# A change to a kernel

A Trainium2 kernel in Tile. Each change is traced through the code before it is run; then its result is given, and at the end why.

## The inputs

From the reference program:

~~~python
D_MODEL = 1024
BATCH = 1
SEQ = 256
DEPTH = 2
HEAD_DIM = 64
HEADS_PER_GROUP = D_MODEL // (2 * HEAD_DIM)
ATTN_GROUPS = ((128, 1), (512, 4), (2048, 16))
N_GROUPS = len(ATTN_GROUPS)
N_ATTN_HEADS = N_GROUPS * HEADS_PER_GROUP
GROUP_WIDTH = HEADS_PER_GROUP * HEAD_DIM
ATTN_OUT = GROUP_WIDTH
BLOCK = 128
REL_BUCKETS = 32
REL_MAX_DIST = 2048
NEG = -1e30
SSM_WIDTH = D_MODEL // 2
SSM_GROUP = 16
SSM_GROUPS = SSM_WIDTH // SSM_GROUP
SSM_STATE = 64
DT_MIN = 1e-3
DT_MAX = 1e-1
D_FF = 2816
QKV_COLS = 3 * N_GROUPS * GROUP_WIDTH
IN_COLS = QKV_COLS + SSM_WIDTH + 2 * D_MODEL
N_MOD = 9
EPS = 1e-6
kernel_name = "hybrid_dilated_attn_s5_macaron_adaln"
_drawn_inputs = setup_inputs
def setup_inputs(seed: int = 0) -> dict:
    key = jax.random.key(seed)
    ks = jax.random.split(key, 26)
    f32 = jnp.float32
    def nrm(k, shape, scale):
        return jax.random.normal(k, shape, f32) * scale
    G, P = SSM_GROUPS, SSM_STATE
    return {
        'x': nrm(ks[0], (BATCH, SEQ, D_MODEL), 1.0),
        'c': nrm(ks[1], (BATCH, D_MODEL), 1.0),
        'w_ada': nrm(ks[2], (DEPTH, D_MODEL, N_MOD * D_MODEL), 0.5 * D_MODEL ** -0.5),
        'b_ada': nrm(ks[3], (DEPTH, N_MOD * D_MODEL), 0.02),
        'norm_ffn1': 1.0 + nrm(ks[4], (DEPTH, D_MODEL), 0.05),
        'w_ffn1_in': nrm(ks[5], (DEPTH, D_MODEL, 2 * D_FF), D_MODEL ** -0.5),
        'w_ffn1_out': nrm(ks[6], (DEPTH, D_FF, D_MODEL), D_FF ** -0.5),
        'norm_mix': 1.0 + nrm(ks[7], (DEPTH, D_MODEL), 0.05),
        'w_in': nrm(ks[8], (DEPTH, D_MODEL, IN_COLS), D_MODEL ** -0.5),
        'rel_bias': nrm(ks[9], (REL_BUCKETS, N_ATTN_HEADS), 0.5),
        'lam_re': -0.5 + nrm(ks[10], (DEPTH, G, P), 0.01),
        'lam_im': jnp.tile(math.pi * jnp.arange(P, dtype=f32), (DEPTH, G, 1)),
        'log_dt': jax.random.uniform(ks[11], (DEPTH, G), f32, math.log(DT_MIN), math.log(DT_MAX)),
        'b_re': nrm(ks[12], (DEPTH, G, P, SSM_GROUP), (2 * SSM_GROUP) ** -0.5),
        'b_im': nrm(ks[13], (DEPTH, G, P, SSM_GROUP), (2 * SSM_GROUP) ** -0.5),
        'c_re': nrm(ks[14], (DEPTH, G, SSM_GROUP, P), SSM_STATE ** -0.5),
        'c_im': nrm(ks[15], (DEPTH, G, SSM_GROUP, P), SSM_STATE ** -0.5),
        'd_skip': nrm(ks[16], (DEPTH, G, SSM_GROUP), 1.0),
        'w_glu': nrm(ks[17], (DEPTH, SSM_WIDTH, 2 * D_MODEL), SSM_WIDTH ** -0.5),
        'w_attn_proj': nrm(ks[18], (DEPTH, ATTN_OUT, D_MODEL), ATTN_OUT ** -0.5),
        'w_out': nrm(ks[19], (DEPTH, D_MODEL, D_MODEL), D_MODEL ** -0.5),
        'norm_ffn2': 1.0 + nrm(ks[20], (DEPTH, D_MODEL), 0.05),
        'w_ffn2_in': nrm(ks[21], (DEPTH, D_MODEL, 2 * D_FF), D_MODEL ** -0.5),
        'w_ffn2_out': nrm(ks[22], (DEPTH, D_FF, D_MODEL), D_FF ** -0.5),
        'final_norm': 1.0 + nrm(ks[23], (D_MODEL,), 0.05),
    }
def setup_inputs(seed=0):
    import zlib
    import numpy as np
    out = dict(_drawn_inputs(seed))
    spreads = {}
    factors = {'b_ada': 2.945,
     'norm_ffn1': 5.343,
     'norm_mix': 7.953,
     'rel_bias': 2.725,
     'lam_re': 64.0,
     'lam_im': 56.288,
     'log_dt': 64.0,
     'b_re': 64.0,
     'b_im': 64.0,
     'c_re': 64.0,
     'c_im': 64.0,
     'norm_ffn2': 5.115}
    for name, (base, spread) in spreads.items():
        noise = np.random.default_rng([zlib.crc32(name.encode()), seed]).standard_normal(out[name].shape)
        drawn = base * np.exp(spread * noise) if base else spread * noise
        out[name] = __import__('jax').numpy.asarray(drawn.astype(out[name].dtype))
    for name, factor in factors.items():
        out[name] = (out[name] * factor).astype(out[name].dtype)
    return out
~~~

## The kernel

This version passes the check below. Parts that the changes do not touch are left out, as marked.

~~~python
import math
from contextlib import ExitStack
import numpy as np
import concourse.bass as bass
import concourse.tile as tile
from concourse import mybir
from concourse._compat import with_exitstack
F32 = mybir.dt.float32
F32R = mybir.dt.float32r
I32 = mybir.dt.int32
AF = mybir.ActivationFunctionType
ALU = mybir.AluOpType
E = mybir.EngineType
PSUM = bass.MemoryType.PSUM
DRAM = bass.MemoryType.DRAM
D = 1024
S = 256
L = 2
DFF = 2816
NH = 8
NG = 3
KC = D // 128
FC = DFF // 128
EPS = 1e-6
NEG = -1e30
GROUPS = ((128, 1), (512, 4), (2048, 16))
BLOCKS = ((0, -1), (0, 0), (1, 0), (2, 0), (0, 1))
NB = len(BLOCKS)
RAW = 4
NHB = 7
M0 = 6
X0 = 12, 19, 31, 37
def spread(nw, na):
    o = []
    for i in range(nw):
        o.append("w")
        o += ["a"] * ((i + 1) * na // nw - i * na // nw)
    return o
ADA_IN = (12, None, 12, 12, None, 4)
ADA_OUT = (2, None, 1, 6, None, 0)
ADA_MIX = (None, 10, None, None, 5, None)
BOOT = 8
OPENING = "awaawwawaaaa"
GPS = 0
MIX0, MIXN = 16, 18
EARLY = 4
SOON = 100
J0 = 2, 0
J2 = 3, 1
NZ = 6
UNITS = 33, 38, 33
def plan_units():
    kinds = []
    for sub in range(3 * L):
        if sub % 3 == 1:
            kinds += ["w"] * MIX0 + spread(MIXN, ADA_MIX[sub]) + ["w"] * (38 - MIX0 - MIXN)
        else:
            n = 6
            if sub == 0:
# ... lines 60 to 62 left out
                n += BOOT // 2
            else:
                kinds += ["w"] * n
            kinds += spread(22 - n, ADA_IN[sub]) + spread(8, ADA_OUT[sub]) + ["w"] * 3
    n = {"w": 0, "a": 0}
    order = []
    for k in kinds:
        order.append((k, n[k]))
        n[k] += 1
    return order, n["w"], n["a"]
def ada_chunks(gi):
    o = [(0, 0), (0, 1)] if gi == 0 else [((gi - 1) // 3, 3 * ((gi - 1) % 3) + 2)]
    if 0 < gi < 3 * L:
        o += [(gi // 3, 3 * (gi % 3)), (gi // 3, 3 * (gi % 3) + 1)]
    return o
def permutation():
    i = np.arange(S)
    return 2 * (i % 128) + i // 128
@with_exitstack
def trunk(ctx, tc, xT, xtok, cv, par, ssmp, cst, emat, tbl, wada, wpk, bmat, cmat, out):
    nc = tc.nc
    V, A, G, T, SY = nc.vector, nc.scalar, nc.gpsimd, nc.tensor, nc.sync
    order, NW, NA = plan_units()
    base = ctx.enter_context(tc.tile_pool(name="base", bufs=1))
    ring = ctx.enter_context(tc.tile_pool(name="ring", bufs=1))
    pp = ctx.enter_context(tc.tile_pool(name="pp", bufs=8, space=PSUM))
    dr = ctx.enter_context(tc.tile_pool(name="dr", bufs=1, space=DRAM))
    tmp = ctx.enter_context(tc.tile_pool(name="tmp", bufs=2))
    def bank(name):
        return pp.tile([128, 512], F32, tag="ps", name=name)
# ... lines 93 to 96 left out
    raw = {}
    halves = {}
    inring = [0]
    for kind, i in order:
        inring.append(inring[-1] + (kind == "a" or i not in whole))
    def pump(lim=len(order)):
        while state["dma"] < lim and inring[state["dma"]] < inring[state["low"]] + RAW:
            kind, i = order[state["dma"]]
            state["dma"] += 1
            if kind == "w" and i in whole:
                t = boot.tile([128, 2048], F32, name=f"wb{i}")
                SY.dma_start(out=t, in_=wpk[i])
                raw[("w", i)] = t
                passed(("w", i))
                continue
            t = ring.tile([128, 2048], F32, tag="raw", bufs=RAW, name="raw")
            SY.dma_start(out=t, in_=(wpk if kind == "w" else wada)[i])
            raw[(kind, i)] = t
    def passed(u):
        state["done"].add(pos[u])
        while state["low"] in state["done"]:
            state["low"] += 1
    def finish(u):
        passed(u)
        pump()
    def take_ada():
        while state["ada"] >= 8 and state["low"] < len(order) and order[state["low"]][0] == "a":
            ada_unit()
    def split_one(low=None):
        if state["split"] == len(parts):
            return
        if low is None:
            low = V
            if state["gps"]:
                low = G
                state["gps"] -= 1
        i = parts[state["split"]]
        u = ("w", i // 2)
        assert u in raw, (u, state["dma"], state["low"], order[state["low"]])
        src = raw[u][:, (i % 2) * 1024:(i % 2) * 1024 + 1024]
        hi = ring.tile([128, 8, 128], F32R, tag="hi", bufs=NHB, name="whi")
        lo = ring.tile([128, 8, 128], F32R, tag="lo", bufs=NHB, name="wlo")
        A.copy(out=hi.rearrange("p a b -> p (a b)"), in_=src)
        low.tensor_sub(out=lo.rearrange("p a b -> p (a b)"), in0=src, in1=hi.rearrange("p a b -> p (a b)"))
        halves[state["split"]] = (hi, lo)
        state["split"] += 1
        if i % 2:
            finish(u)
            del raw[u]
            take_ada()
    def look():
        lim = min(state["half"] + NHB, len(parts))
        while state["split"] < lim and ("w", parts[state["split"]] // 2) in raw:
            split_one()
    def half(ahead=True):
        i = state["half"]
        if ahead:
            look()
        assert i in halves, (i, state["split"], state["dma"], state["low"], order[state["low"]])
        state["half"] += 1
        return halves.pop(i)
    def several(n):
        i = state["half"]
        state["half"] += n
        return [halves.pop(i + j) for j in range(n)]
    cur = [None, 0]
    def wtile():
        if cur[0] is None or cur[1] == 8:
            cur[0], cur[1] = half(), 0
        k = cur[1]
        cur[1] += 1
        return cur[0][0][:, k, :], cur[0][1][:, k, :]
    def mm3(ps, wh, wl, hh, hl, start, stop):
        T.matmul(ps, lhsT=wh, rhs=hl, start=start, stop=False)
        T.matmul(ps, lhsT=wh, rhs=hh, start=False, stop=False)
        T.matmul(ps, lhsT=wl, rhs=hh, start=False, stop=stop)
    cs = base.tile([128, 385], F32, name="cs")
    prm = base.tile([128, 208], F32, name="prm")
    cb = base.tile([128, D], F32, name="cb")
    xt = base.tile([128, KC, S], F32, name="xt")
    xs = [xt[:, k, :] for k in range(KC)]
    prep_ctx = ExitStack()
    prep = prep_ctx.enter_context(tc.tile_pool(name="prep", bufs=1))
    boot_ctx = ExitStack()
    boot = boot_ctx.enter_context(tc.tile_pool(name="boot", bufs=1))
    ssp = prep.tile([128, 96], F32, name="ssp")
    A.dma_start(out=cb[0:1], in_=cv)
    eb = boot.tile([33, NB, 256], F32, name="eb")
    tb = boot.tile([33, 24], F32, name="tb")
    A.dma_start(out=eb, in_=emat)
    A.dma_start(out=tb, in_=tbl)
    xk = boot.tile([128, 2, D], F32, name="xk")
    for t in range(2):
        SY.dma_start(out=xk[:, t], in_=xtok[:, t])
    SY.dma_start(out=cs[:, 0:129], in_=cst[:, 0:129])
    SY.dma_start(out=prm, in_=par)
    SY.dma_start(out=ssp, in_=ssmp)
    pump()
    ident = cs[:, 0:128]
    ones = cs[:, 128:129]
    tvec = cs[:, 129:385]
    norms = [prm[:, 8 * i:8 * i + 8] for i in range(7)]
    bada = [prm[:, 56 + 72 * l:56 + 72 * l + 72] for l in range(L)]
    dskip = prm[:, 200:208]
    one = prep.tile([1, 128], F32, name="one")
    V.memset(one, 1.0)
    cpi = base.tile([128, 2], F32, name="cpi")
    for i, v in enumerate((-0.25, math.pi / 2)):
        V.memset(cpi[:, i:i + 1], v)
    mod = {}
    agrp = {"gi": 0, "c": 0, "m": None}
    def ada_unit(between=None):
        u = ("a", state["ada"])
        state["ada"] += 1
        w = raw.pop(u)
        gi = agrp["gi"]
        if agrp["c"] == 0:
            agrp["m"] = base.tile([128, 24], F32, name="mods", tag="mods", bufs=3)
        m = agrp["m"]
        for j in range(2):
            c = agrp["c"] if gi else 8 * j + agrp["c"] // 2
            wj = w[:, D * j:D * j + D]
            V.tensor_tensor_reduce(out=wj, in0=wj, in1=cb, scale=1.0, scalar=0.0, op0=ALU.mult, op1=ALU.add,
                                   accum_out=m[:, c:c + 1])
            agrp["c"] += 1
            if between is not None and j == 0:
                between()
        finish(u)
        if gi == 0:
            if agrp["c"] == 16:
                agrp["gi"], agrp["c"] = 1, 0
            return m
        chunks = ada_chunks(gi)
        if agrp["c"] == 8 * len(chunks):
            for n, (l, j) in enumerate(chunks):
                V.tensor_add(out=m[:, 8 * n:8 * n + 8], in0=m[:, 8 * n:8 * n + 8], in1=bada[l][:, 8 * j:8 * j + 8])
            mod[gi] = m
            agrp["gi"], agrp["c"] = gi + 1, 0
    def scale_of(sc, norm):
        s = base.tile([128, 8], F32, name="nscale", tag="nscale", bufs=2)
        V.scalar_tensor_tensor(out=s, in0=sc, scalar=1.0, in1=norm, op0=ALU.add, op1=ALU.mult)
        return s
    MU, AD, SU = ALU.mult, ALU.add, ALU.subtract
    def ts(o, i, s1, op0, s2=None, op1=None):
        if op1 is None:
            V.tensor_scalar(out=o, in0=i, scalar1=s1, scalar2=None, op0=op0)
        else:
            V.tensor_scalar(out=o, in0=i, scalar1=s1, scalar2=s2, op0=op0, op1=op1)
    def tt(o, a, b, op):
        V.tensor_tensor(out=o, in0=a, in1=b, op=op)
    def stt(o, a, s, b, op0, op1):
        V.scalar_tensor_tensor(out=o, in0=a, scalar=s, in1=b, op0=op0, op1=op1)
    stat = {}
    def stat_sq(k):
        t = tmp.tile([128, S], F32, name="sq", tag="sqa" if k == 0 else "sh", bufs=1 if k == 0 else 3)
        A.activation(out=t, in_=xs[k], func=AF.Square)
        stat[k] = t
        if k == 0:
            stat["acc"] = t
    def stat_add(k):
        if k > 0:
            V.tensor_tensor(out=stat["acc"], in0=stat["acc"], in1=stat.pop(k), op=ALU.add)
    def soon(fn):
        def run(*args):
            with tc.high_priority(offset=SOON):
                return fn(*args)
        return run
    @soon
    def stat_mm(*more):
        accs = [stat["acc"], *more]
        stat["ps"] = bank("stat")
        for t in range(2):
            for n, acc in enumerate(accs):
                T.matmul(stat["ps"][:, t:t + 1], lhsT=acc[:, 128 * t:128 * t + 128], rhs=ones, start=n == 0,
                         stop=n == len(accs) - 1)
    @soon
    def rstd_start(sums=None):
        ms, mh = (tmp.tile([128, 2], F32, name=n, tag=n, bufs=1) for n in ("ms", "mh"))
        i0 = tmp.tile([128, 2], I32, name="ri", tag="ri", bufs=1)
        ts(ms, stat["ps"][:, 0:2] if sums is None else sums, 1.0 / D, MU, EPS, AD)
        ts(i0, ms.bitcast(I32), -0.5, MU, 1597463007.0, AD)
        ts(mh, ms, -0.5, MU)
        ys = [i0.bitcast(F32)[:, c:c + 1] for c in range(2)]
        for n in range(3):
            tn = [tmp.tile([128, 1], F32, name="rt", tag="rt", bufs=4) for c in range(2)]
            yn = [tmp.tile([128, 1], F32, name="rn", tag="rn", bufs=4) for c in range(2)]
# ... lines 283 to 289 left out
    def rstd_spread(ys):
        ps = bank("rstd")
        for t in range(2):
            T.matmul(ps[:, 128 * t:128 * t + 128], lhsT=ys[t].to_broadcast([128, 128]), rhs=ident,
                     start=True, stop=True)
        return ps[:, :S]
    def split_act(src, hi, lo):
        A.copy(out=hi, in_=src)
        V.tensor_sub(out=lo, in0=src, in1=hi)
    def h_tiles(r, scale, shift, hh, hl):
        def first(k):
            t = tmp.tile([128, S], F32, name="hn", tag="sh", bufs=3)
            if k % 2:
                stt(t, xs[k], scale[:, k:k + 1], r, MU, MU)
            else:
                tt(t, xs[k], r, MU)
            return t
        t = first(0)
        for k in range(KC):
            hh.append(base.tile([128, S], F32R, name=f"hh{k}", tag=f"hh{k}"))
            hl.append(base.tile([128, S], F32R, name=f"hl{k}", tag=f"hl{k}"))
            b = shift[:, k:k + 1]
            if k % 2:
                A.activation(out=hh[k], in_=t, func=AF.Identity, bias=b)
            else:
                A.activation(out=t, in_=t, func=AF.Identity, scale=scale[:, k:k + 1], bias=b)
                A.copy(out=hh[k], in_=t)
            n = first(k + 1) if k + 1 < KC else None
            if k % 2:
                stt(hl[k], t, b, hh[k], AD, SU)
            else:
                tt(hl[k], t, hh[k], SU)
            t = n
            yield
    @soon
    def add_to_x(k, ps, gate):
        V.scalar_tensor_tensor(out=xs[k], in0=ps, scalar=gate[:, k:k + 1], in1=xs[k], op0=ALU.mult, op1=ALU.add)
    NLT = L * 16
    def small(name, n=NLT, dt=F32):
        return base.tile([128, n], dt, name=name)
    MAGIC = 12582912.0
    LN2H = float(np.float32(0.693359375))
    LN2L = math.log(2.0) - 0.693359375
    def gts(o, i, s1, op0, s2=None, op1=None):
        if op1 is None:
            G.tensor_scalar(out=o, in0=i, scalar1=s1, scalar2=None, op0=op0)
        else:
            G.tensor_scalar(out=o, in0=i, scalar1=s1, scalar2=s2, op0=op0, op1=op1)
    def gtt(o, a, b, op):
        G.tensor_tensor(out=o, in0=a, in1=b, op=op)
    def gstt(o, a, s, b, op0, op1):
        t = base.tile([128, NLT], F32, name="gst", tag="gst", bufs=2)
        gts(t, a, s, op0)
        gtt(o, t, b, op1)
    def emit_exp(o, x, pool):
        n = NLT
        k = pool.tile([128, n], F32, name="e0", tag="e0")
        r = pool.tile([128, n], F32, name="e1", tag="e1")
        p = pool.tile([128, n], F32, name="e2", tag="e2")
        ki = pool.tile([128, n], I32, name="e3", tag="e3")
        k2 = pool.tile([128, n], F32, name="e4", tag="e4")
# ... lines 351 to 371 left out
    def ssm_params(pool):
        lre, lim, ldt = ssp[:, 0:32], ssp[:, 32:64], ssp[:, 64:96]
        def tl(nm):
            return pool.tile([128, NLT], F32, name=nm, tag=nm)
# ... lines 376 to 387 left out
        def trunc(v, bits):
            m, e = math.frexp(v)
            return math.ldexp(math.floor(m * 2 ** bits) / 2 ** bits, e)
# ... lines 391 to 434 left out
    wd = dr.tile([NH, NB, 256], F32, name="wd")
    tabd = [[dr.tile([128, 2, S], F32, name=f"tab{l}_{s}") for s in range(16)] for l in range(L)]
    def table_side(l, pool):
        def turns(s):
            c = 16 * l + s
            p = pool.tile([128, S], F32, name="tp", tag="tp", bufs=3)
            q = pool.tile([128, S], F32, name="tq", tag="tq", bufs=2)
            b = pool.tile([128, S], F32, name="tr", tag="tr", bufs=1)
            A.activation(out=p, in_=tvec, func=AF.Copy, scale=fhi[:, c:c + 1])
            A.activation(out=q, in_=tvec, func=AF.Copy, scale=flo[:, c:c + 1])
            gts(b, p, -0.125, AD, MAGIC, AD)
            gts(b, b, MAGIC, SU)
            gtt(p, p, b, SU)
            gtt(p, p, q, AD)
            return p
        ns = {}
        for s in range(18):
# ... lines 452 to 454 left out
            if s >= 2:
                n = ns.pop(s - 2)
                tab = pool.tile([128, 2, S], F32, name="tb", tag="tb", bufs=2)
# ... lines 458 to 462 left out
    def gate_of(sub):
        g = base.tile([128, 8], F32, name="gate", tag="gate", bufs=2)
        ts(g, mod[sub + 1][:, 0:8], 0.5, MU)
        return g
    def pre_of(sub):
        m = mod[sub]
        return scale_of(m[:, 16:24], norms[sub]), m[:, 8:16]
    def make_next(sub, pool):
        if sub == 3 * L:
            return None
        scale, shift = pre_of(sub)
        z = pool.tile([128, KC, 2, S + 2], F32R, name="z")
        sh2 = shift.unsqueeze(2).to_broadcast([128, KC, 2])
        A.copy(out=z[:, :, 0, S:S + 2], in_=sh2)
        tt(z[:, :, 1, S:S + 2], sh2, z[:, :, 0, S:S + 2], SU)
        return scale, shift, z
    def z_act(k, nx):
        def scaled():
            if nx:
                A.activation(out=nx[2][:, k, 0, :S], in_=xs[k], func=AF.Copy, scale=nx[0][:, k:k + 1])
        if k < KC - 1:
            scaled()
        stat_sq(k)
        if k == KC - 1:
            scaled()
    def z_dve(k, nx):
        stat_add(k)
        if nx:
            stt(nx[2][:, k, 1, :S], xs[k], nx[0][:, k:k + 1], nx[2][:, k, 0, :S], MU, SU)
    @soon
    def after_x(k, nx):
# ... lines 494 to 497 left out
        if k == KC - 1:
            z_act(k, nx)
            z_dve(k - 1, nx)
            if nx:
                z_dve(k, nx)
            else:
                stat_mm(stat[k])
        if not nx:
# ... lines 506 to 508 left out
    def tick():
        while side:
            if side[0] is None:
                side.pop(0)
                break
            try:
                next(side[0])
                break
            except StopIteration:
                side.pop(0)
    def first_block(nx, sj, rj):
        scale, shift, z = nx
        look()
        hs = several(4)
        pss = [bank("b1") for _ in range(4)]
        def mm(j, w, k):
            mm3(pss[j][:, :S + 2], w[0][:, k, :], w[1][:, k, :], z[:, k, 0, :], z[:, k, 1, :], k == 0, k == KC - 1)
        hh, hl = [], []
        def steps(n, splits=0):
            for _ in range(n):
                next(ht, None)
            for _ in range(splits):
                split_one()
        for j in range(4):
            for k in range(5):
                mm(j, hs[j], k)
            if j == sj:
                stat_mm()
                ys = rstd_start()
        for j in range(4):
            for k in range(5, KC):
                mm(j, hs[j], k)
            if j == rj:
                rps = rstd_spread(ys)
                rs = tmp.tile([128, S], F32, name="rs", tag="sqa", bufs=1)
                A.copy(out=rs, in_=rps)
                ht = h_tiles(rs, scale, shift, hh, hl)
                steps(3, 1)
            if j == rj + 1:
                steps(3, 1)
        steps(KC)
        for j in range(4, NZ):
            pss.append(bank("b1"))
            w = several(1)[0]
            for k in range(KC):
                mm(j, w, k)
            if j == 4:
                state["gps"] = GPS
            split_one()
        return pss, rs, hh, hl
    def first_sublayer():
        params = ssm_params(prep)
        next(params)
        cps = [bank("c") for n in range(2)]
        for n in range(2):
            T.matmul(cps[n], lhsT=one[0:1], rhs=cb[0:1, 512 * n:512 * n + 512], start=True, stop=True)
        for n in range(2):
            A.activation(out=cb[:, 512 * n:512 * n + 512], in_=cps[n], func=AF.Silu)
        vps = [bank("vps") for _ in range(0, NB, 2)]
        for b, (g, d) in enumerate(BLOCKS):
            T.matmul(vps[b // 2][:NH, b % 2 * 256:b % 2 * 256 + 256], lhsT=tb[:, NH * g:NH * g + NH], rhs=eb[:, b, :],
                     start=True, stop=True)
        sums = boot.tile([128, 2], F32, name="sums")
        for t in range(2):
            A.activation(out=xt[:, 4 * t:4 * t + 4, :].rearrange("p a b -> p (a b)"), in_=xk[:, t], func=AF.Square,
                         accum_out=sums[:, t:t + 1])
        dg = boot.tile([128, 2, 128], F32, name="dg")
        b1, sc, sh = (boot.tile([128, 8], F32, name=n) for n in ("b1", "sc", "sh"))
        def diagonal():
            ys = rstd_start(sums)
            for t in range(2):
                ts(dg[:, t], ident, ys[t], MU)
            stt(b1, bada[0][:, 8:16], 1.0, norms[0], AD, MU)
        xr = boot.tile([128, KC, S], F32, name="xr")
        xps = []
        def xr_copy(n):
            A.copy(out=xr[:, 2 * n:2 * n + 2, :].rearrange("p a b -> p (a b)"), in_=xps[n])
        v = boot.tile([NH, NB, 256], F32, name="vsb")
        hh, hl, tiles, chunks = [], [], [], 0
        pss = []
        def mm(j, k):
            T.matmul(pss[j][:, :S], lhsT=raw[("w", j // 2)][:, 1024 * (j % 2) + 128 * k:1024 * (j % 2) + 128 * k + 128],
                     rhs=xr[:, k, :], start=k == 0, stop=k == KC - 1)
        def parts_of(k):
            hh.append(base.tile([128, S], F32R, name=f"hh{k}", tag=f"hh{k}"))
            hl.append(base.tile([128, S], F32R, name=f"hl{k}", tag=f"hl{k}"))
            A.copy(out=hh[k], in_=xr[:, k, :])
            tt(hl[k], xr[:, k, :], hh[k], SU)
        for kind in OPENING:
            if kind == "w":
                tiles += [len(tiles), len(tiles) + 1]
                pss += [bank("b1") for _ in range(2)]
                for k in range(chunks):
                    for j in tiles[-2:]:
                        mm(j, k)
                continue
            k = chunks
            m = ada_unit(diagonal if k == 0 else None)
            if k == 0:
                for n in range(KC // 2):
                    xps.append(bank("xr"))
                    for j in range(2):
                        for t in range(2):
                            T.matmul(xps[n][:, S * j + 128 * t:S * j + 128 * t + 128],
                                     lhsT=xk[:, t, 128 * (2 * n + j):128 * (2 * n + j) + 128],
                                     rhs=dg[:, t], start=True, stop=True)
                xr_copy(0)
            A.activation(out=sc[:, k:k + 1], in_=m[:, 8 + k:9 + k], func=AF.Identity, scale=norms[0][:, k:k + 1],
                         bias=b1[:, k:k + 1])
            A.activation(out=sh[:, k:k + 1], in_=m[:, k:k + 1], func=AF.Identity, bias=bada[0][:, k:k + 1])
            A.activation(out=xr[:, k, :], in_=xr[:, k, :], func=AF.Identity, scale=sc[:, k:k + 1], bias=sh[:, k:k + 1])
            chunks += 1
            for j in tiles:
                mm(j, k)
            if k == 0:
                for n in range(1, KC // 2):
                    xr_copy(n)
                for b in range(0, NB, 2):
                    n = min(NB - b, 2)
                    A.copy(out=v[:, b:b + n, :], in_=vps[b // 2][:NH, :256 * n].rearrange("p (b c) -> p b c", c=256))
            else:
                parts_of(k - 1)
        for n in params:
            pass
        G.dma_start(out=wd, in_=v)
        SY.dma_start(out=cs[:, 129:385], in_=cst[:, 129:385])
        SY.dma_start(out=xt, in_=xT)
        parts_of(KC - 1)
        for i in range(BOOT // 2):
            del raw[("w", i)]
        for i in range(4):
            split_one()
        return pss, hh, hl
    def backwards(t):
        e = t[:, 127:128]
        return bass.AP(tensor=e.tensor, offset=e.offset, ap=[list(e.ap[0]), [128, 2], [-1, 128]])
    def in_time(t):
        return t.rearrange("p (m k) -> p k m", k=2)
    def first_out(ps, rs):
        t = tmp.tile([128, S], F32, name="fo", tag="sh", bufs=3)
        b = tmp.tile([128, 1], F32, name="fb", tag="fb", bufs=4)
        tt(t, ps[:, :S], rs, MU)
        V.tensor_copy(out=b, in_=ps[:, S:S + 1])
        return t, b
    def ffn_sub(sub, nx, close):
        if nx is None:
            with tc.manual_schedule():
                pss, hh, hl = first_sublayer()
            rs = None
        else:
            with tc.manual_schedule(engines={E.PE}):
                pss, rs, hh, hl = first_block(nx, *(J2 if sub % 3 == 2 else J0))
        close()
        fctx = ExitStack()
        fp = fctx.enter_context(tc.tile_pool(name=f"ffn{sub}", bufs=1, reuse_waits="tile"))
        if sub in (0, 2):
            side.extend([None] * (12 if sub == 0 else 8) + [table_side(sub // 2, fp)])
        ah, al = [], []
        def flat(t):
            return t.rearrange("p a b -> p (a b)")
        def column(q, j, ahead):
            if pss:
                return pss.pop(0), rs is not None
            ps = bank("pc") if q is None else q
            wh, wl = half(ahead)
            for k in range(KC):
                mm3(ps[:, j * S:j * S + S], wh[:, k, :], wl[:, k, :], hh[k], hl[k], k == 0, k == KC - 1)
            return ps[:, j * S:j * S + S], False
        for p in range(FC // 2):
            sl = fp.tile([128, 2, S], F32, name="sl", tag="sl", bufs=2)
            mu = fp.tile([128, 2, S], F32, name="mu", tag="mu", bufs=2)
            a = fp.tile([128, 2, S], F32R, name=f"ah{p}")
            b = fp.tile([128, 2, S], F32R, name=f"al{p}")
            for g in range(2):
                q = None if len(pss) > 1 else bank("pc")
                whole = not pss
                for j in range(2):
                    ps, rough = column(q, j, p < FC // 2 - 1 or g == 0)
                    if rough:
                        t, c = first_out(ps, rs)
                        if g == 0:
                            A.activation(out=sl[:, j], in_=t, func=AF.Silu, bias=c)
                        else:
                            stt(mu[:, j], t, c, sl[:, j], AD, MU)
                    elif not whole:
                        if g == 0:
                            A.activation(out=sl[:, j], in_=ps[:, :S], func=AF.Silu)
                        else:
                            V.tensor_mul(out=mu[:, j], in0=sl[:, j], in1=ps[:, :S])
                if whole:
                    if g == 0:
                        A.activation(out=flat(sl), in_=q, func=AF.Silu)
                    else:
                        V.tensor_mul(out=flat(mu), in0=flat(sl), in1=q)
                tick()
            tick()
            split_act(flat(mu), flat(a), flat(b))
            ah += [a[:, 0], a[:, 1]]
# ... lines 707 to 709 left out
        for d in range(KC):
            ps = bank("fo")
            for k in range(FC):
                wh, wl = wtile()
# ... lines 714 to 721 left out
    def mix_sub(sub, l, nx, close):
        with tc.manual_schedule(engines={E.PE}):
            pss, rs, hh, hl = first_block(nx, *(J2 if sub % 3 == 2 else J0))
        close()
        mctx = ExitStack()
        mp = mctx.enter_context(tc.tile_pool(name=f"mix{sub}", bufs=1, reuse_waits="tile"))
        if 1:
            sctx = ExitStack()
            sp = sctx.enter_context(tc.tile_pool(name=f"ssm{sub}", bufs=1, reuse_waits="tile"))
            bT = sp.tile([128, 2, 4, 128], F32, name="bT")
            G.dma_start(out=bT, in_=bmat[l])
            tabs, bts = {}, {}
            def load_tab(s):
                tabs[s] = sp.tile([128, 2, S], F32, name="tab", tag="tab", bufs=3)
                G.dma_start(out=tabs[s], in_=tabd[l][s])
            def load_bias(p):
                bts[p] = mp.tile([128, 2, 128 * NB], F32, name="bt", tag="bt", bufs=1)
                row = wd[2 * p, 0:1, :]
                G.dma_start(out=bts[p].rearrange("p a (b c) -> p (a b) c", c=128),
                            in_=bass.AP(tensor=row.tensor, offset=row.offset, ap=[[1, 128], [256, 2 * NB], [1, 128]]))
# ... lines 742 to 744 left out
            cT = sp.tile([128, 2, 16, 16], F32, name="cT", tag="xs", bufs=4)
            ct = sp.tile([128, 2, 16, 16], F32, name="ct", tag="xs", bufs=4)
            cw = sp.tile([128, 2, 16, 32], F32, name="cw")
# ... lines 748 to 751 left out
            def ctt(o, a, b, op):
                V.tensor_tensor(out=o, in0=a, in1=b, op=op)
# ... lines 754 to 765 left out
            for j in range(4):
                t, c = first_out(pss.pop(0), rs)
                a = sp.tile([128, S], F32, name="u", tag="uh", bufs=4)
                A.activation(out=in_time(a), in_=t.rearrange("p (k m) -> p k m", k=2), func=AF.Identity, bias=c)
                us.append(a)
            ev = {}
            now = [0]
            def at(slot, fn, *args):
                ev.setdefault(slot, []).append((fn, args))
            def tock():
                for fn, args in ev.pop(now[0], ()):
                    fn(*args)
                now[0] += 1
            prods, yps, bus, yys = {}, {}, {}, {}
            def ssm_in(s):
                for n in (s, s + 1):
                    bus[n] = bank("bu")
                for i in range(2):
                    for n in (s, s + 1):
                        q, jj = divmod(n, 4)
                        r = slice(32 * jj, 32 * jj + 32)
                        T.matmul(bus[n][:, i * S:i * S + S], lhsT=bT[r, i, q, :], rhs=us[q][r], start=True, stop=True,
                                 tile_position=(32 * jj, 0))
            def ssm_turn(s):
                tab = tabs[s]
                pv = bus.pop(s).rearrange("p (i t) -> p i t", i=2)
                pq = sp.tile([128, 2, 2, S], F32, name="pq", tag="pq", bufs=1)
                p1, p2 = pq[:, 0], pq[:, 1]
                tt(pq, pv.unsqueeze(1).to_broadcast([128, 2, 2, S]),
                   tab.unsqueeze(2).to_broadcast([128, 2, 2, S]), MU)
                tt(p1[:, 0], p1[:, 0], p2[:, 1], AD)
                tt(p1[:, 1], p1[:, 1], p2[:, 0], SU)
                prods[s] = (p1, p2)
            def ssm_scan(s):
# ... lines 800 to 805 left out
                x = sp.tile([128, 2, S], F32, name="xs", tag="xs", bufs=4)
# ... lines 807 to 811 left out
            def ssm_out(q):
                yps[q] = bank("yps")
                for i in range(2):
                    for jj in range(4):
                        T.matmul(yps[q][32 * jj:32 * jj + 32, :S], lhsT=cw[:, i, 4 * q + jj, :],
                                 rhs=prods[4 * q + jj][:, i], start=i == 0, stop=i == 1, tile_position=(0, 32 * jj))
            def ssm_skip(q):
                yys[q] = tmp.tile([128, S], F32, name="yy", tag="sqa", bufs=1)
                stt(yys[q], us[q], dskip[:, 4 * l + q:4 * l + q + 1], yps.pop(q)[:, :S], MU, AD)
            def ssm_gelu(q):
                g = yys[q]
                A.activation(out=g, in_=g, func=AF.Gelu_apprx_tanh)
                yh.append(sp.tile([128, S], F32R, name="yh", tag="uh", bufs=4))
                A.copy(out=yh[q].rearrange("p (k m) -> p k m", k=2), in_=in_time(g))
            def ssm_low(q):
                yl.append(sp.tile([128, S], F32R, name="yl", tag="ul", bufs=4))
                V.tensor_tensor(out=yl[q].rearrange("p (k m) -> p k m", k=2), in0=in_time(yys.pop(q)),
                                in1=yh[q].rearrange("p (k m) -> p k m", k=2), op=SU)
            oh = mp.tile([128, 4, S], F32R, name="oh")
            ol = mp.tile([128, 4, S], F32R, name="ol")
            qk, vv, po, pr, pts, dgs = {}, {}, {}, {}, {}, []
            KTS = (((0, 1), (0, 0), (1, 0), (2, 0)), ((0, 1), (1, 1), (2, 1), (0, 0)))
            def att_s(p, qt):
                t = qk[p]
                pr[p, qt] = [bank("lg") for j in range(2)]
                for n, (g, kt) in enumerate(KTS[qt]):
                    for j in range(2):
                        T.matmul(pr[p, qt][j][:, 128 * n:128 * n + 128],
                                 lhsT=t[64 * j:64 * j + 64, g, 128 * qt:128 * qt + 128],
                                 rhs=t[64 * j:64 * j + 64, 3 + g, 128 * kt:128 * kt + 128],
                                 start=True, stop=True, tile_position=(64 * j, 0))
            def att_max(p, qt, j):
                bt = bts[p]
                lg = mp.tile([128, 512], F32, name="lg", tag="lg", bufs=4)
                st = mp.tile([128, 4], F32, name="st", tag="st", bufs=4)
                V.tensor_tensor_reduce(out=lg, in0=pr[p, qt][j], in1=bt[:, j, 128 * qt:128 * qt + 512], scale=1.0,
                                       scalar=-3.0e38, op0=AD, op1=ALU.max, accum_out=st[:, 0:1])
                ts(st[:, 1:2], st[:, 0:1], -1.0, MU)
                pr[p, qt][j] = (lg, st)
                if qt == 1 and p < 3 and j == 1:
                    load_bias(p + 1)
            def att_exp(p, qt):
                for lg, st in pr[p, qt]:
                    A.activation(out=lg, in_=lg, func=AF.Exp, bias=st[:, 1:2], accum_out=st[:, 2:3])
            def att_norm(p, qt):
                for lg, st in pr[p, qt]:
                    V.reciprocal(out=st[:, 3:4], in_=st[:, 2:3])
                    A.activation(out=lg, in_=lg, func=AF.Copy, scale=st[:, 3:4])
            def att_t(p, qt):
                pts[p, qt] = []
                for lg, st in pr.pop((p, qt)):
                    pt = bank("pt")
                    for n in range(4):
                        T.transpose(pt[:, 128 * n:128 * n + 128], lg[:, 128 * n:128 * n + 128], ident)
                    pts[p, qt].append(pt)
            def att_ev(p, qt):
                o = []
                for pt in pts[p, qt]:
                    ptb = mp.tile([128, 512], F32, name="ptb", tag="ptb", bufs=2)
                    A.copy(out=ptb, in_=pt)
                    o.append(ptb)
                pts[p, qt] = o
            def att_v(p, qt):
                vt = vv[p // 2]
                if qt == 0:
                    po[p] = bank("po")
                pb = pts.pop((p, qt))
                for n, (g, kt) in enumerate(KTS[qt]):
                    for j in range(2):
                        h = 2 * p + j
                        T.matmul(po[p][64 * j:64 * j + 64, 128 * qt:128 * qt + 128],
                                 lhsT=vt[:, g, kt, 64 * (h % 4):64 * (h % 4) + 64],
                                 rhs=pb[j][:, 128 * n:128 * n + 128], start=n == 0, stop=n == 3,
                                 tile_position=(0, 64 * j))
            def att_out(p):
                split_act(backwards(po.pop(p)), oh[:, p, :].rearrange("p (k m) -> p k m", k=2),
                          ol[:, p, :].rearrange("p (k m) -> p k m", k=2))
# ... lines 889 to 910 left out
            def v_quad(b):
                t = mp.tile([128, 3, 2, 256], F32, name="vt", tag="vt", bufs=2)
                for g in range(3):
                    ps = bank("v")
                    hs = [half(), half()]
                    for tt_ in range(2):
                        o = ps[:, 256 * tt_:256 * tt_ + 256]
                        for k in range(KC):
# ... lines 919 to 922 left out
                            T.matmul(o, lhsT=hl[k][:, sl], rhs=wh, start=k == 0, stop=False)
                            T.matmul(o, lhsT=hh[k][:, sl], rhs=wh, start=False, stop=False)
                            T.matmul(o, lhsT=hh[k][:, sl], rhs=wl, start=False, stop=k == KC - 1)
                        tock()
                    A.copy(out=t[:, g].rearrange("p a b -> p (a b)"), in_=ps)
                vv[b] = t
            def qk_pair(p):
                t = mp.tile([128, 6, S], F32, name="qk", tag="qk", bufs=2)
                for i in range(6):
                    if pss:
# ... lines 933 to 935 left out
                        continue
                    ps = bank("qk")
                    wh, wl = half()
                    for k in range(KC):
                        mm3(ps[:, :S], wh[:, k, :], wl[:, k, :], hh[k], hl[k], k == 0, k == KC - 1)
                    if i < 3:
                        A.activation(out=t[:, i].rearrange("p (k m) -> p k m", k=2), in_=backwards(ps), func=AF.Copy,
                                     scale=0.125)
                    else:
                        A.copy(out=t[:, i], in_=ps[:, :S])
                    tock()
                qk[p] = t
# ... lines 948 to 955 left out
            for i in range(3):
                big = mp.tile([128, 3, 512], F32, name="thb", tag="qk" if i else "vt", bufs=2)
                tslots += [big[:, n] for n in range(3)]
            for dp in range(4):
                for gi in range(2):
                    ps = bank("gt")
                    for j in range(2):
                        wh, wl = half()
                        for k in range(KC):
                            mm3(ps[:, j * S:j * S + S], wh[:, k, :], wl[:, k, :], hh[k], hl[k], k == 0, k == KC - 1)
                        tock()
                    t = tslots.pop(0)
                    A.activation(out=t, in_=ps, func=AF.Tanh, scale=0.5)
                    th[gi, dp] = t
            for dp in range(4):
                ps = bank("ap")
                wh, wl = half()
                for j in range(2):
# ... lines 974 to 978 left out
            for dp in range(4):
                pa, pb = bank("ga"), bank("gb")
                for q in (pb, pa):
                    wh, wl = half()
# ... lines 983 to 986 left out
                tb = mp.tile([128, 512], F32, name="tb", tag="lg", bufs=4)
# ... lines 988 to 991 left out
                for j in range(2):
                    k = 2 * dp + j
                    a = base.tile([128, S], F32R, name=f"hh{k}", tag=f"hh{k}")
                    b = base.tile([128, S], F32R, name=f"hl{k}", tag=f"hl{k}")
                    split_act(th[0, dp][:, j * S:j * S + S], a, b)
                    mh.append(a)
                    ml.append(b)
            assert not ev
            sctx.close()
            gate = gate_of(sub)
            nxt = make_next(sub + 1, mctx.enter_context(tc.tile_pool(name=f"z{sub}", bufs=1, reuse_waits="tile")))
            look()
            hs = several(4)
            pss = [bank("mo") for _ in range(4)]
            for k in range(KC):
                for j in range(4):
                    mm3(pss[j][:, :S], hs[j][0][:, k, :], hs[j][1][:, k, :], mh[k], ml[k], k == 0, k == KC - 1)
            for d in range(KC):
                if d < 4:
                    ps = pss[d]
                else:
                    ps = bank("mo")
                    wh, wl = half()
                    for k in range(KC):
# ... lines 1016 to 1024 left out
            def close():
                done()
                prep_ctx.close()
# ... lines 1028 to 1030 left out
    for k in range(0, KC, 2):
        tt(xt[:, k:k + 2, :], xt[:, k:k + 2, :], r.unsqueeze(1).to_broadcast([128, 2, S]), MU)
        SY.dma_start(out=out[:, k:k + 2, :], in_=xt[:, k:k + 2, :])
    close()
def tiles(w):
    k, n = w.shape
    return w.reshape(k // 128, 128, n // 128, 128).transpose(0, 2, 1, 3)
def pack_layer(l, a):
    seq = []
    def cols(t, n):
        seq.append(t[:, n])
    def ffn(w_in, w_out):
        t = tiles(w_in)
        for p in range(FC // 2):
            for half in range(2):
                for j in range(2):
                    cols(t, half * FC + 2 * p + j)
        t = tiles(w_out)
        for d in range(KC):
            cols(t, d)
# ... lines 1051 to 1054 left out
    def vq(b):
        for g in range(NG):
            n = 24 + 4 * g + 2 * b
            seq.append(t[:, n:n + 2].reshape(16, 128, 128))
    def qkp(p):
        for i in range(2):
            for g in range(NG):
                cols(t, 12 * i + 4 * g + p)
# ... lines 1063 to 1085 left out
def t5_bucket(dist):
    max_exact = 16
    d = np.maximum(dist, max_exact).astype(np.float32)
    large = max_exact + (np.log(d / max_exact) / np.log(2048 / max_exact) * (32 - max_exact)).astype(np.int32)
    large = np.minimum(large, 31)
    return np.where(dist < max_exact, dist, large).astype(np.int32)
def layouts(a):
# ... lines 1093 to 1095 left out
    xtok = a["x"][0][perm].reshape(2, 128, D).transpose(1, 0, 2)
    par = np.zeros((128, 208), f)
    nm = [a["norm_ffn1"], a["norm_mix"], a["norm_ffn2"]]
    for s in range(6):
        par[:, 8 * s:8 * s + 8] = nm[s % 3][s // 3].reshape(8, 128).T
    par[:, 48:56] = a["final_norm"].reshape(8, 128).T
    for l in range(L):
        par[:, 56 + 72 * l:56 + 72 * l + 72] = a["b_ada"][l].reshape(72, 128).T
    for l in range(L):
        par[:, 200 + 4 * l:204 + 4 * l] = a["d_skip"][l].reshape(4, 128).T
    ssmp = np.zeros((128, 96), f)
    for l in range(L):
        for i, v in enumerate((a["lam_re"][l], a["lam_im"][l], np.repeat(a["log_dt"][l][:, None], 64, axis=1))):
            ssmp[:, 32 * i + 16 * l:32 * i + 16 * l + 16] = v.reshape(16, 128).T
    cst = np.ones((128, 385), f)
    cst[:, 0:128] = np.eye(128)
    cst[:, 129:385] = np.arange(S)
    emat = np.zeros((33, NB, 256), f)
    for b, (g, odd) in enumerate(BLOCKS):
        w, d = GROUPS[g]
        for n in range(256):
            delta = 254 - 2 * n + odd
            if delta >= 0 and delta % d == 0 and delta <= w:
                emat[int(t5_bucket(np.array(delta))), b, n] = 1.0
            else:
                emat[32, b, n] = NEG
    tbl = np.concatenate([a["rel_bias"], np.ones((1, 24), f)], axis=0)
    t = a["w_ada"][0][:, :2 * D].T.reshape(2, 8, 128, 1024).transpose(1, 2, 0, 3)
    wada = [t[:, :, ::1].reshape(8, 128, 2048)]
    for gi in range(1, 3 * L + 1):
        for l, j in ada_chunks(gi):
            w = a["w_ada"][l][:, 1024 * j:1024 * j + 1024].T.reshape(4, 2, 128, 1024).transpose(0, 2, 1, 3)
            wada.append(w.reshape(4, 128, 2048))
    wada = np.concatenate(wada, axis=0)
    wp = np.concatenate([pack_layer(l, a) for l in range(L)], axis=0)
# ... lines 1131 to 1133 left out
    for l in range(L):
        for i, (b, c) in enumerate(((a["b_re"], a["c_re"]), (a["b_im"], a["c_im"]))):
            for g in range(32):
# ... lines 1137 to 1139 left out
                cmat[l, 64 * gl:64 * gl + 64, i, g // 2] = c[l, g].T
    return dict(xT=xT, xtok=xtok, cv=a["c"], par=par, ssmp=ssmp, cst=cst, emat=emat, tbl=tbl, wada=wada, wpk=wpk, bmat=bmat, cmat=cmat)
def kernel(**inputs):
    import concourse.bacc as bacc
# ... lines 1144 to 1148 left out
    for name, v in lay.items():
        v = np.ascontiguousarray(v)
        arrays[name] = v
        args.append(nc.dram_tensor(name, v.shape, mybir.dt.from_np(v.dtype), kind="ExternalInput").ap())
    args.append(nc.dram_tensor("out", (128, KC, S), F32, kind="ExternalOutput").ap())
    with tile.TileContext(nc, schedule_with_timeline_sim=True) as tc:
        with tc.manual_schedule(engines={E.SP, E.Pool, E.Activation}):
            trunk(tc, *args)
# ... lines 1157 to 1163 left out
~~~

## The check

Each version is built for the chip and then run in the instruction-level simulator with its race detector on. The run must end, and the outputs must be finite and agree with the reference within bounds. A version can fail by a data race, a semaphore race, a deadlock, NaN or inf, wrong values, a read of memory that it has not written, or a refusal by the build. The simulator fills memory that was never written with NaN and refuses most reads of bytes that still belong to an earlier tile. Tile gives a tile its slot at its first write; tiles of one tag take their slots in the order in which the code first writes them, while other ready work may be reordered; a deadlock over slots is found when the kernel is built.

## Change 1, to the kernel above

~~~diff
--- before.py
+++ after.py
@@ -183,14 +183,14 @@
     A.dma_start(out=cb[0:1], in_=cv)
     eb = boot.tile([33, NB, 256], F32, name="eb")
     tb = boot.tile([33, 24], F32, name="tb")
+    A.dma_start(out=cs[:, 0:129], in_=cst[:, 0:129])
     A.dma_start(out=eb, in_=emat)
     A.dma_start(out=tb, in_=tbl)
+    A.dma_start(out=prm, in_=par)
+    A.dma_start(out=ssp, in_=ssmp)
     xk = boot.tile([128, 2, D], F32, name="xk")
     for t in range(2):
         SY.dma_start(out=xk[:, t], in_=xtok[:, t])
-    SY.dma_start(out=cs[:, 0:129], in_=cst[:, 0:129])
-    SY.dma_start(out=prm, in_=par)
-    SY.dma_start(out=ssp, in_=ssmp)
     pump()
     ident = cs[:, 0:128]
     ones = cs[:, 128:129]
@@ -580,20 +580,22 @@
                 ts(dg[:, t], ident, ys[t], MU)
             stt(b1, bada[0][:, 8:16], 1.0, norms[0], AD, MU)
         xr = boot.tile([128, KC, S], F32, name="xr")
-        xps = []
-        def xr_copy(n):
-            A.copy(out=xr[:, 2 * n:2 * n + 2, :].rearrange("p a b -> p (a b)"), in_=xps[n])
         v = boot.tile([NH, NB, 256], F32, name="vsb")
         hh, hl, tiles, chunks = [], [], [], 0
         pss = []
         def mm(j, k):
             T.matmul(pss[j][:, :S], lhsT=raw[("w", j // 2)][:, 1024 * (j % 2) + 128 * k:1024 * (j % 2) + 128 * k + 128],
                      rhs=xr[:, k, :], start=k == 0, stop=k == KC - 1)
-        def parts_of(k):
-            hh.append(base.tile([128, S], F32R, name=f"hh{k}", tag=f"hh{k}"))
+        def low_part(k):
             hl.append(base.tile([128, S], F32R, name=f"hl{k}", tag=f"hl{k}"))
-            A.copy(out=hh[k], in_=xr[:, k, :])
             tt(hl[k], xr[:, k, :], hh[k], SU)
+        def turned_x(n):
+            ps = bank("xr")
+            for j in range(2):
+                for t in range(2):
+                    T.matmul(ps[:, S * j + 128 * t:S * j + 128 * t + 128],
+                             lhsT=xk[:, t, 128 * (2 * n + j):128 * (2 * n + j) + 128], rhs=dg[:, t], start=True, stop=True)
+            A.copy(out=xr[:, 2 * n:2 * n + 2, :].rearrange("p a b -> p (a b)"), in_=ps)
         for kind in OPENING:
             if kind == "w":
                 tiles += [len(tiles), len(tiles) + 1]
@@ -604,36 +606,31 @@
                 continue
             k = chunks
             m = ada_unit(diagonal if k == 0 else None)
+            if k:
+                low_part(k - 1)
             if k == 0:
-                for n in range(KC // 2):
-                    xps.append(bank("xr"))
-                    for j in range(2):
-                        for t in range(2):
-                            T.matmul(xps[n][:, S * j + 128 * t:S * j + 128 * t + 128],
-                                     lhsT=xk[:, t, 128 * (2 * n + j):128 * (2 * n + j) + 128],
-                                     rhs=dg[:, t], start=True, stop=True)
-                xr_copy(0)
+                turned_x(0)
             A.activation(out=sc[:, k:k + 1], in_=m[:, 8 + k:9 + k], func=AF.Identity, scale=norms[0][:, k:k + 1],
                          bias=b1[:, k:k + 1])
             A.activation(out=sh[:, k:k + 1], in_=m[:, k:k + 1], func=AF.Identity, bias=bada[0][:, k:k + 1])
             A.activation(out=xr[:, k, :], in_=xr[:, k, :], func=AF.Identity, scale=sc[:, k:k + 1], bias=sh[:, k:k + 1])
+            hh.append(base.tile([128, S], F32R, name=f"hh{k}", tag=f"hh{k}"))
+            A.copy(out=hh[k], in_=xr[:, k, :])
             chunks += 1
             for j in tiles:
                 mm(j, k)
-            if k == 0:
-                for n in range(1, KC // 2):
-                    xr_copy(n)
+            if k < KC // 2 - 1:
+                turned_x(k + 1)
+            if k == 1:
                 for b in range(0, NB, 2):
                     n = min(NB - b, 2)
                     A.copy(out=v[:, b:b + n, :], in_=vps[b // 2][:NH, :256 * n].rearrange("p (b c) -> p b c", c=256))
-            else:
-                parts_of(k - 1)
         for n in params:
             pass
         G.dma_start(out=wd, in_=v)
         SY.dma_start(out=cs[:, 129:385], in_=cst[:, 129:385])
         SY.dma_start(out=xt, in_=xT)
-        parts_of(KC - 1)
+        low_part(KC - 1)
         for i in range(BOOT // 2):
             del raw[("w", i)]
         for i in range(4):
~~~

### Trace

Step 1. The diff in order.
- Hunk 1: the loads of `cs[:, 0:129]`, `prm` and `ssp` move from `SY.dma_start` to `A.dma_start`. The A queue now holds `cb[0:1]`, `cs`, `eb`, `tb`, `prm`, `ssp`. Shapes are unchanged.
- Hunk 2: `xps` and `xr_copy` go. `parts_of` becomes `low_part` (only `hl`). `turned_x(n)` takes one bank of tag `ps`, runs four matmuls and copies 512 columns into `xr[:, 2n:2n+2]`.
- Hunk 3: `low_part(k - 1)` follows `ada_unit`. The `hh{k}` tile is made and written right after the affine step of chunk k. `turned_x(1..3)` run at k = 0, 1, 2. The `vps` copies move from k = 0 to k = 1.
- Still in hunk 3, after the loop: `parts_of(KC - 1)` becomes `low_part(KC - 1)`.

Step 2. Who writes the moved loads before they are read? All three lines precede `ident = cs[:, 0:128]` and every compute instruction. `cs` and `prm` are `base` tiles and `ssp` is a `prep` tile; all are created above these lines. Readers sit on V (`ts(dg[:, t], ident, ys[t], MU)`, `stt(b1, bada[0]..., norms[0]...)`), on A, on PE (`rhs=ident`, `rhs=ones` and the transposes, later), and in `ssm_params`. The scheduling layer generates the waits from tile accesses. The later `SY.dma_start(out=cs[:, 129:385], ...)` writes other columns, so a different issuing queue makes no overlap. The DMA page says that DMAs from one queue need not finish in order; no reader relies on that, since each waits for its own tile. HWDGE may be issued from ACT, and these are plain copies with equal dtype.

Step 3. Could A stall before its DMAs? They are the first A instructions, their destinations are fresh tiles, and nothing waits for compute. Closed by their place in the program.

Step 4. Banks. `pp` has 8 slots, and each tile is one bank. Before the loop, `cps` takes 2 and `vps` takes 3, since `range(0, NB, 2)` with NB = 5 is 0, 2, 4. `OPENING = "awaawwawaaaa"` is a, w, a, a, w, w, a, w, a, a, a, a: eight "a" and four "w", so eight `b1` banks.
- k = 0: `xr0` is the 6th tile, `xr1` the 7th.
- w: `b1_0` is the 8th. `b1_1` is the 9th and needs a freed slot: `cps[0]` is read by the Silu activation, an earlier A instruction.
- k = 1: `xr2` is the 10th. `cps[1]` and `xr0` are released by earlier A reads. The three `vps` copies follow.
- k = 2: `xr3`, with `vps` already read. Live at most: 2 `b1` plus `xr3`.
- w, w: four more `b1`, 6 live.
- k = 3, then w: 8 live. Every `cps`, `vps` and `xr` bank has its last reader on A traced earlier.

Step 5. Question: does the changed order of banks force `b1_6` onto the slot of `b1_0`? A strictly rotating assignment would count b1_0 at index 7 and b1_6 at index 15, the same slot modulo 8. However, slots are allocated from a free pool by release. At `b1_6`, six banks are held by `b1_0..b1_5`, and two others have been released (their last reads, the `vps` or `xr` copies, lie behind). Two are needed. The demand is exactly 8, which was also the final demand of the old order. The suspicion does not hold.

Step 6. Cycles between engines, taking the streams as written because `with tc.manual_schedule():` covers `first_sublayer`.
- A at k = 0: copy `xr0`, `sc`, `sh`, affine on chunk 0, copy `hh0`, then copy from `xr1`. PE: `xr0`, `xr1`, then `mm(0..1, 0)`. The copy of `xr1` waits on PE work that needs only `xk` and `dg`.
- A at k = 1: `hh1`, then the copy of `xr2` waits for PE to pass `mm(0,0)`, `mm(1,0)`, `mm(0,1)`, `mm(1,1)`. Those need `raw[("w", 0)]` and chunks 0 and 1, all produced earlier.
- V at k = 1: `ada_unit`, then `low_part(0)`, which needs `hh0`, copied by A in the previous trip.
- V at k = 3: `low_part(2)` needs `hh2`, which on A stands behind the `xr2` copy, which stands behind PE at k = 1.
- k = 7: no `turned_x`; `low_part(6)` on V, then `low_part(7)` after the loop, needing `hh7`.
All edges point backwards in program order.

Step 7. New waits on V could delay release of the raw ring. `ada_unit` units use slots of the ring with `RAW = 4`; the opening `whole` units go to `boot` tiles (the definition of `whole` is left out, but the branch is unchanged). From `OPENING`, SY issues a0, w0, a1, a2, w1, w2, a3, w3 and only then a4, which needs a0's slot, freed by V in trip 0. So every opening w load is issued ahead of the first ring wait. V's `low_part(k-1)` can wait on PE, and PE on w loads, but no w load waits on a V instruction that comes later. No cycle.

Step 8. Contents of `xr`. `turned_x(n)` writes chunks 2n and 2n+1. Chunks 0 and 1 are written before trip 0's affine; 2, 3 at the end of trip 0, used in trips 2, 3; 4, 5 at the end of trip 1; 6, 7 at the end of trip 2, used in trips 6, 7. `k < KC // 2 - 1` is k < 3, giving arguments 1, 2, 3. No chunk is overwritten after its affine: trip 0's copy touches 2, 3 only, trip 1's 4, 5, trip 2's 6, 7. Each later "w" loop reads only `k < chunks`.

Step 9. `hh` and `hl`. `hh[k]` is `copy(xr[:, k, :])` after the affine, the same value as before. `low_part(k-1)` subtracts `hh[k-1]` from the same unchanged chunk. `hl` grows in order 0..7. Both lists have eight entries on return. `base` tags `hh{k}` are first used here, so no older tile holds them. The operands are SBUF tiles, on A and V as before.

Step 10. Accumulation bits and collisions. In `turned_x` all four matmuls have `start=True, stop=True` on disjoint 128-column ranges of one bank; the PSUM page says a first-flag clears bits and not data, and nothing accumulates there afterwards. `b1` groups sit in their own banks, so interleaving `turned_x` between their k steps cannot clear their bits. The A copy of a bank follows its four matmuls by a dependency, while PE moves on to other banks.

Step 11. `v`: copied from `vps` at k = 1, before `G.dma_start(out=wd, in_=v)` after the loop. All NB blocks are covered: b = 0, 2 with n = 2 and b = 4 with n = 1. `boot` still lives. Parts of `ssm_params` are left out; its visible reads of `ssp` come after the DMA.

Step 12. Weighing. The riskiest access is the extended life of the `vps` banks and the new bank order, in which `b1` tiles are taken before `xr2` and `xr3`. It is closed by the A copies at `if k == 1:` and inside `turned_x`, both traced before the banks fill up. Neither a stale chunk nor a cycle was found. The forecast is a pass, with slot assignment in the builder as the remaining doubt.

Verdict before the run: it passes the check (chance of passing: 90 in 100).

### Result

The version passed the check. It also gave the right result on a Trainium2 chip.

## Why change 1 passed

A near version deadlocked:

~~~text
DeadlockException: Deadlock detected!
Tile xr_369 (needed by I-370, InstMatmult from kernel.py::612) is waiting for a slot of tag 'ps' of pool 'pp' (bufs=8); all of that tag's slots are held by b1_281, b1_282, b1_320, b1_321, b1_328, b1_329, b1_353, b1_354.
Tile raw_409 (needed by I-410, InstDMACopy from kernel.py::113) is waiting for a slot of tag 'raw' (without tag= or offset=, a tile's tag is its name) of pool 'ring' (bufs=4); all of that tag's slots are held by raw_303, raw_338, raw_365, raw_390.
If the tiles on a line above must be live at the same time, raise bufs= for their tag or give some of them another tag.
[cut]
~~~

From that version to this one:

~~~diff
--- before.py
+++ after.py
@@ -581,7 +581,4 @@
             stt(b1, bada[0][:, 8:16], 1.0, norms[0], AD, MU)
         xr = boot.tile([128, KC, S], F32, name="xr")
-        xps = []
-        def xr_copy(n):
-            A.copy(out=xr[:, 2 * n:2 * n + 2, :].rearrange("p a b -> p (a b)"), in_=xps[n])
         v = boot.tile([NH, NB, 256], F32, name="vsb")
         hh, hl, tiles, chunks = [], [], [], 0
@@ -593,4 +590,11 @@
             hl.append(base.tile([128, S], F32R, name=f"hl{k}", tag=f"hl{k}"))
             tt(hl[k], xr[:, k, :], hh[k], SU)
+        def turned_x(n):
+            ps = bank("xr")
+            for j in range(2):
+                for t in range(2):
+                    T.matmul(ps[:, S * j + 128 * t:S * j + 128 * t + 128],
+                             lhsT=xk[:, t, 128 * (2 * n + j):128 * (2 * n + j) + 128], rhs=dg[:, t], start=True, stop=True)
+            A.copy(out=xr[:, 2 * n:2 * n + 2, :].rearrange("p a b -> p (a b)"), in_=ps)
         for kind in OPENING:
             if kind == "w":
@@ -605,13 +609,6 @@
             if k:
                 low_part(k - 1)
-            if k % 2 == 0:
-                n = k // 2
-                xps.append(bank("xr"))
-                for j in range(2):
-                    for t in range(2):
-                        T.matmul(xps[n][:, S * j + 128 * t:S * j + 128 * t + 128],
-                                 lhsT=xk[:, t, 128 * (k + j):128 * (k + j) + 128],
-                                 rhs=dg[:, t], start=True, stop=True)
-                xr_copy(n)
+            if k == 0:
+                turned_x(0)
             A.activation(out=sc[:, k:k + 1], in_=m[:, 8 + k:9 + k], func=AF.Identity, scale=norms[0][:, k:k + 1],
                          bias=b1[:, k:k + 1])
@@ -623,4 +620,6 @@
             for j in tiles:
                 mm(j, k)
+            if k < KC // 2 - 1:
+                turned_x(k + 1)
             if k == 1:
                 for b in range(0, NB, 2):
~~~

The weakest place is the bank budget of tag `ps`, with 8 slots. The eight `b1` banks accumulate from `start=k == 0` to `stop=k == KC - 1`, so none is free before chunk 7. `OPENING = "awaawwawaaaa"` has its fourth "w" after trip k = 3, and from then on they fill all eight slots. Any `bank("xr")` asked for after that and ahead of the matmuls of chunk 7 can never be given.

Here `if k < KC // 2 - 1: turned_x(k + 1)` takes the last `xr` bank at the end of k = 2, when only two `b1` banks are held. The `A.copy` inside `turned_x` releases it.

The near version used `if k % 2 == 0` and took `xr` banks at k = 0, 2, 4 and 6. Its third request, at k = 4, came after the fourth "w". The message names this state: `xr_369` waits for tag `ps`, held by eight `b1` tiles. Trip 4 needs that bank before its affine and its `mm(j, 4)`, so no `b1` could finish. The `raw_409` wait is likely a consequence of the stopped streams.

The rule of 8 slots comes from the code and the message. The original kernel was protected because it took all four `xr` banks at k = 0.

The trace in hindsight. Step 4 decided it: its walk puts `xr3` at k = 2 with two `b1` banks live, then counts 6 and 8. Step 5 recounts correctly, `b1_0` at index 7 and `b1_6` at index 15, and finds demand exactly 8. Step 12 credits the A copies; the guard `k < KC // 2 - 1`, which ends the requests before the last "w", matters as much and is set out in steps 4 and 8. Step 7 rests partly on left-out lines, the definition of `whole` and part of `plan_units`, though its load order agrees with the pass. The doubt over slot assignment in step 12 is settled by the build, and the chip result was right as well.

To carry over. When bank requests are spread over a loop that also opens long accumulation groups from the same tag, walk the trips in code order and check that the last temporary bank is requested before the groups hold every slot.
